# A change to a kernel

A Trainium2 kernel in Tile. Each change is traced through the code before it is run; then its result is given, and at the end why.

## The reference

~~~python
import numpy as np
def setup_inputs():
    batch, n_q_heads, n_kv_heads, seq, head_dim = (8, 8, 2, 1024, 64)
    return {'q': np.random.randn(batch, n_q_heads, seq, head_dim).astype(np.float32) * 0.1, 'k': np.random.randn(batch, n_kv_heads, seq, head_dim).astype(np.float32) * 0.1, 'v': np.random.randn(batch, n_kv_heads, seq, head_dim).astype(np.float32) * 0.1}
def reference(q: np.ndarray, k: np.ndarray, v: np.ndarray) -> np.ndarray:
    n_q_heads = q.shape[1]
    n_kv_heads = k.shape[1]
    heads_per_group = n_q_heads // n_kv_heads
    head_dim = q.shape[-1]
    scale = 1.0 / np.sqrt(head_dim)
    output = np.zeros_like(q)
    for g in range(n_kv_heads):
        q_start = g * heads_per_group
        q_end = q_start + heads_per_group
        q_group = q[:, q_start:q_end, :, :].copy()
        k_group = k[:, g:g + 1, :, :].copy()
        v_group = v[:, g:g + 1, :, :].copy()
        scores = scale * np.matmul(q_group, k_group.transpose(0, 1, 3, 2))
        scores_max = np.max(scores, axis=-1, keepdims=True)
        attn = np.exp(scores - scores_max)
        attn = attn / (np.sum(attn, axis=-1, keepdims=True) + 1e-08)
        output[:, q_start:q_end, :, :] = np.matmul(attn, v_group)
    return output.astype(np.float32)
import numpy as _np_drawn
_drawn = setup_inputs
def setup_inputs():
    _np_drawn.random.seed(158817809)
    return _drawn()
~~~

## The kernel

This version passes the check below.

~~~python
import math
from contextlib import ExitStack
import concourse.bass as bass
import concourse.tile as tile
from concourse import bass_utils, mybir
from concourse._compat import with_exitstack
from concourse.masks import make_identity
CURVE_A, CURVE_B = 0.32988085, -0.33401025
GROUP = 6
POOL_STEP = -1
def make_plan(nj, nkc):
    QK, PV, P1, NORM = 0.216, 0.1225, 0.603, 0.555
    EXP, AND, LINE, PRODUCT = (0.065, 0.4265), (0.20, 0.133), (0.20, 0.133), (0.16, 0.27)
    CHAIN = (AND, LINE, PRODUCT, PRODUCT)
    FROM_PE, FROM_ACT, FROM_DVE, FROM_POOL = 0.26, 0.17, 0.10, 0.15
    LIVE_A, LIVE_D, PENDING, PER_JOB, LEAD, FIRST, AHEAD, FIRST_PV = 30, 6, 10, 2, 4, 4, 0.08, 2.0
    INF = 1e9
    ops = []
    pe = act = dve = 0.0
    a_free, bank, obank_free = [0.0, 0.0], [0.0, 0.0], [0.0, 0.0]
    todo = [list(range(nkc)) for _ in range(nj)]
    taken = [0] * nj
    job_a = job_d = 0
    open_jobs, next_job, rem, obank = [], 0, {}, {}
    open_a = None
    ready, home, uses = {}, {}, {}
    p1q, chainq, normq, cur = [], [], [], []
    live = {"A": 0, "D": 0}
    pending = normed = 0
    a_id = d_id = -1
    def first_free(slots):
        return min(range(len(slots)), key=lambda s: slots[s])
    while normed < nj:
        best = None
        while job_a < nj and not todo[job_a]:
            job_a += 1
        job_d = max(job_d, job_a + (LEAD if job_a >= FIRST else 0))
        while job_d < nj and (taken[job_d] >= PER_JOB or not todo[job_d]):
            job_d += 1
        if job_a < nj:
            t = INF
            if open_a is not None:
                t = max(pe, open_a["t"])
            elif live["A"] < LIVE_A:
                t = max(pe, min(a_free))
            if t < INF:
                best = min(best or (INF,), (t - AHEAD, 1, "qk", 0, t))
        if job_d < nj and job_d <= job_a + LEAD + 1 and pending < PENDING:
            if cur or live["D"] < LIVE_D:
                t = max(pe, min(bank))
                if t < INF:
                    best = min(best or (INF,), (t, 2, "qk", 1, t))
        for i, s in enumerate(open_jobs):
            for c in rem[s]:
                at = max(pe, FIRST_PV, ready.get(s * nkc + c, INF))
                if at < INF:
                    best = min(best or (INF,), (at, 3 + i, "pv", (s, c)))
        if len(open_jobs) < 2 and next_job < nj:
            at = min(ready.get(next_job * nkc + c, INF) for c in range(nkc))
            at = max(pe, FIRST_PV, min(obank_free), at)
            if at < INF:
                best = min(best or (INF,), (at, 3 + len(open_jobs), "open", next_job))
        for q, p, kind in ((normq, 0, "norm"), (p1q, 1, "p1"), (chainq, 2, "chain")):
            if q:
                at = q[0][0]
                if kind != "chain" or q[0][3] != POOL_STEP:
                    at = max(dve, at)
                best = min(best or (INF,), (at, p, kind, 0))
        if cur and job_d >= nj and not p1q:
            best = min(best or (INF,), (dve, 9, "flush", 0))
        t, _, kind, arg = best[:4]
        if kind == "qk":
            t = best[4]
            pe = t + QK
            j = job_d if arg else job_a
            cell = j * nkc + todo[j].pop(0)
            if not arg:
                if open_a is None:
                    slot = first_free(a_free)
                    a_id += 1
                    live["A"] += 1
                    open_a = {"slot": slot, "t": a_free[slot], "cells": []}
                    a_free[slot] = INF
                o = open_a
                ops.append((t, "qk", cell, "A", a_id, o["slot"], len(o["cells"])))
                o["cells"].append(cell)
                home[cell] = ("A", a_id)
                if len(o["cells"]) == 2 or not any(todo[job_a:]):
                    act = max(act, pe + FROM_PE)
                    ops.append((act, "exp", a_id, tuple(o["cells"])))
                    act += EXP[0] + EXP[1] * len(o["cells"])
                    a_free[o["slot"]] = act + FROM_ACT
                    uses[("A", a_id)] = len(o["cells"])
                    for x in o["cells"]:
                        ready[x] = act + FROM_ACT
                    open_a = None
            else:
                taken[j] += 1
                k = first_free(bank)
                bank[k] = INF
                pending += 1
                ops.append((t, "qk", cell, "D", k, 0, 0))
                p1q.append((pe + FROM_PE, cell, k))
        elif kind == "open":
            o = first_free(obank_free)
            obank[arg] = o
            obank_free[o] = INF
            open_jobs.append(arg)
            rem[arg] = list(range(nkc))
            next_job += 1
        elif kind == "pv":
            s, c = arg
            cell = s * nkc + c
            opens = len(rem[s]) == nkc
            rem[s].remove(c)
            done = not rem[s]
            ops.append((t, "pv", s, cell, opens, done, obank[s]))
            pe = t + PV
            h = home[cell]
            uses[h] -= 1
            if not uses[h]:
                live[h[0]] -= 1
            if done:
                open_jobs.remove(s)
                normq.append((pe + FROM_PE, s))
        elif kind == "norm":
            s = normq.pop(0)[1]
            ops.append((t, "norm", s))
            dve = t + NORM
            obank_free[obank[s]] = dve + FROM_DVE
            normed += 1
        elif kind == "p1":
            _, cell, k = p1q.pop(0)
            if not cur:
                d_id += 1
                live["D"] += 1
            ops.append((t, "p1", cell, k, d_id, len(cur)))
            dve = t + P1
            bank[k] = dve + FROM_DVE
            cur.append(cell)
            home[cell] = ("D", d_id)
            if len(cur) == GROUP:
                chainq.append((dve, d_id, cur, 0))
                cur = []
        elif kind == "flush":
            chainq.append((dve, d_id, cur, 0))
            cur = []
        else:
            _, g, cells, step = chainq.pop(0)
            ops.append((t, "chain", g, len(cells), step))
            end = t + CHAIN[step][0] + CHAIN[step][1] * len(cells)
            dve = end if step != POOL_STEP else dve
            if step + 1 < len(CHAIN):
                at = end + FROM_POOL if step == POOL_STEP else end
                at += FROM_DVE if step + 1 == POOL_STEP else 0.0
                chainq.insert(0, (at, g, cells, step + 1))
            else:
                pending -= len(cells)
                uses[("D", g)] = len(cells)
                for x in cells:
                    ready[x] = dve + FROM_DVE
    return sorted(ops, key=lambda o: o[0])
@with_exitstack
def kernel_body(
    ctx: ExitStack,
    tc: tile.TileContext,
    q: bass.AP,
    k: bass.AP,
    v: bass.AP,
    out: bass.AP,
):
    nc = tc.nc
    FP32 = mybir.dt.float32
    BF16 = mybir.dt.bfloat16
    FP16 = mybir.dt.float16
    U16 = mybir.dt.uint16
    AF = mybir.ActivationFunctionType
    ALU = mybir.AluOpType
    SYNC = mybir.DependencyInfo(
        mybir.DependencyClass.Sync, mybir.DependencyReason.DATA
    )
    B, H, S, D = q.shape
    G = k.shape[1]
    HPG = H // G
    NKC = S // 128
    QBS = 512
    HALF = S // 2
    NHC = NKC // 2
    NQS = QBS // 128
    E1 = D + 1
    PIECE = 256
    WARM = 28
    scale = 1.0 / math.sqrt(D)
    bits_scale = 128.0 * scale * math.log2(math.e)
    bits_bias = 128.0 * 127.0
    jobs = [(b, h, side) for b in range(B) for h in range(H) for side in range(2)]
    plan = make_plan(len(jobs), NKC)
    const_pool = ctx.enter_context(tc.tile_pool(name="constp", bufs=1))
    scr_pool = ctx.enter_context(
        tc.tile_pool(name="scr", bufs=6, space=bass.MemoryType.DRAM)
    )
    first_pool = ctx.enter_context(tc.tile_pool(name="firstp", bufs=1))
    qT_pool = ctx.enter_context(tc.tile_pool(name="qTpool", bufs=10))
    kT_pool = ctx.enter_context(tc.tile_pool(name="kTpool", bufs=4))
    pa_pool = ctx.enter_context(tc.tile_pool(name="papool", bufs=30))
    pd_pool = ctx.enter_context(tc.tile_pool(name="pdpool", bufs=6))
    tmp_pool = ctx.enter_context(tc.tile_pool(name="tmppool", bufs=2))
    ostage_pool = ctx.enter_context(tc.tile_pool(name="ostage", bufs=10))
    recip_pool = ctx.enter_context(tc.tile_pool(name="recip", bufs=10))
    def psum_pools(name, n):
        return [
            ctx.enter_context(
                tc.tile_pool(name=f"{name}{i}", bufs=1, space=bass.MemoryType.PSUM)
            )
            for i in range(n)
        ]
    apools, dbanks, obanks = psum_pools("aps", 2), psum_pools("dps", 2), psum_pools("ops", 2)
    ident = const_pool.tile([128, 128], BF16)
    make_identity(nc, ident)
    vsets, ksets = [], []
    for s in range(2):
        vs = const_pool.tile([128, G, NKC, E1], BF16, name=f"vset{s}")
        nc.gpsimd.memset(vs[:, :, :, D], 1.0)
        vsets.append(vs)
        ks = const_pool.tile([128, G, 2, S], BF16, name=f"kset{s}")
        for side in range(2):
            if s == 0:
                nc.vector.memset(ks[(1 - side) * D : (2 - side) * D, :, side, :], 0.0)
        ksets.append(ks)
    qT = {}
    kT = {}
    scratch = {}
    last_score = [None]
    def cast(key, src):
        scr = scr_pool.tile([S * D], BF16, name="scr_" + key[0])
        dma = nc.gpsimd.dma_start(
            out=scr.rearrange("(p f) -> p f", f=1024),
            in_=src.rearrange("(p s) d -> p (s d)", s=1024 // D),
        )
        if last_score[0] is not None:
            tc.add_manual_dep(dma.ins, last_score[0].name, SYNC, reason="pace")
        scratch[key] = scr
    def transpose(key, dst, n):
        rows = slice(n * PIECE, (n + 1) * PIECE)
        src = scratch[key].rearrange("(r c) -> r c", c=2 * D)
        nc.sync.dma_start_transpose(out=dst[:, rows], in_=src[rows, :])
    def transpose_k(b, g, n):
        if n == 0:
            kT[(b, g)] = kT_pool.tile([128, HALF], BF16, name="kT")
        transpose(("k", b, g), kT[(b, g)], n)
    def place_k(b, g, side, parity):
        nc.gpsimd.dma_start(
            out=ksets[b % 2][
                side * D : (side + 1) * D, g, side, parity * HALF : (parity + 1) * HALF
            ],
            in_=kT[(b, g)][parity * D : (parity + 1) * D, :],
        )
    def transpose_q(b, h, n):
        if n == 0:
            qT[(b, h)] = qT_pool.tile([128, HALF], BF16, name="qT")
        transpose(("q", b, h), qT[(b, h)], n)
    def place_v(b, g):
        for two in range(2):
            nc.sync.dma_start(
                out=vsets[b % 2][:, g, two * NHC : (two + 1) * NHC, 0:D],
                in_=scratch[("v", b, g)].rearrange(
                    "(c p two d) -> two p c d", p=128, two=2, d=D
                )[two],
            )
    def first_loads():
        fk = first_pool.tile([128, NHC, 2, D], FP32, name="fk")
        fq = first_pool.tile([128, NHC, 2, D], FP32, name="fq")
        vf = first_pool.tile([128, NHC, 2, D], FP32, name="vf")
        rows = "(c p two) d -> p c two d"
        halves = (slice(0, NHC // 2), slice(NHC // 2, NHC))
        for eng, f, src in ((nc.sync, fk, k[0, 0]), (nc.scalar, fq, q[0, 0])):
            for half in halves:
                eng.dma_start(
                    out=f[:, half], in_=src.rearrange(rows, p=128, two=2)[:, half]
                )
        nc.sync.dma_start(out=vf, in_=v[0, 0].rearrange(rows, p=128, two=2))
        cast(("q", 0, 1), q[0, 1])
        for two in range(2):
            nc.gpsimd.tensor_copy(
                out=vsets[0][:, 0, two * NHC : (two + 1) * NHC, 0:D],
                in_=vf[:, :, two, :],
            )
        for side in range(2):
            nc.gpsimd.memset(ksets[1][(1 - side) * D : (2 - side) * D, :, side, :], 0.0)
        warm = obanks[1].tile([128, 128], FP32, name="ops1")
        for n in range(WARM):
            nc.tensor.matmul(warm, lhsT=ident, rhs=ident, start=True, stop=True)
        hk = first_pool.tile([128, NHC, 3, D], BF16, name="hk")
        hq = first_pool.tile([128, NHC, 2 * D], BF16, name="hq")
        tk = dbanks[0].tile([128, 2, HALF], BF16, name="dps0")
        tq = dbanks[1].tile([128, HALF], BF16, name="dps1")
        qT[(0, 0)] = qT_pool.tile([128, HALF], BF16, name="qT")
        lo, hi = slice(0, D), slice(D, 2 * D)
        def turn_k(w, half):
            for c in range(NHC)[half]:
                nc.tensor.transpose(
                    tk[:, w, c * 128 : (c + 1) * 128],
                    hk[:, c, w : w + 2, :].rearrange("p w d -> p (w d)"),
                    ident,
                )
        def put_k(side, parity, half):
            part = (lo, hi)[side]
            cols = slice(half.start * 128, half.stop * 128)
            nc.vector.tensor_copy(
                out=ksets[0][part, 0, side, parity * HALF : (parity + 1) * HALF][:, cols],
                in_=tk[part, side ^ parity, cols],
            )
        for half in halves:
            nc.vector.tensor_copy(out=hk[:, half, 0:2, :], in_=fk[:, half])
            turn_k(0, half)
            nc.scalar.copy(
                out=hq[:, half], in_=fq[:, half].rearrange("p c two d -> p c (two d)")
            )
            for c in range(NHC)[half]:
                nc.tensor.transpose(tq[:, c * 128 : (c + 1) * 128], hq[:, c, :], ident)
        nc.scalar.copy(out=qT[(0, 0)], in_=tq)
        nc.vector.tensor_copy(out=hk[:, :, 2, :], in_=fk[:, :, 0, :])
        put_k(0, 0, slice(0, NHC))
        turn_k(1, slice(0, NHC))
        put_k(0, 1, slice(0, NHC))
        put_k(1, 0, slice(0, NHC))
        put_k(1, 1, slice(0, NHC))
    p_of = {}
    psum = {}
    groups = {}
    temps = {}
    ops_of = {}
    def score(cell, kind, n, slot, col):
        b, h, side = jobs[cell // NKC]
        c = cell % NKC
        if kind == "A":
            if col == 0:
                psum[("A", n)] = apools[slot].tile([128, 2, QBS], FP32, name=f"aps{slot}")
            dst = psum[("A", n)][:, col, :]
        else:
            dst = psum[cell] = dbanks[n].tile([128, QBS], FP32, name=f"dps{n}")
        last_score[0] = nc.tensor.matmul(
            dst,
            lhsT=ksets[b % 2][:, h // HPG, side, c * 128 : (c + 1) * 128],
            rhs=qT[(b, h)],
            start=True,
            stop=True,
        ).ins
    def exps(n, cells):
        pt = pa_pool.tile([128, 2, QBS], BF16, name="pa")
        m = len(cells)
        nc.scalar.activation(
            out=pt[:, 0:m], in_=psum.pop(("A", n))[:, 0:m], func=AF.Exp, scale=scale
        )
        for col, cell in enumerate(cells):
            p_of[cell] = pt[:, col, :]
    def exp_bits(cell, n, g, slot):
        if slot == 0:
            groups[g] = pd_pool.tile([128, GROUP, QBS], U16, name="pd")
        nc.vector.tensor_scalar(
            out=groups[g][:, slot],
            in0=psum.pop(cell),
            scalar1=bits_scale,
            scalar2=bits_bias,
            op0=ALU.mult,
            op1=ALU.add,
        )
        p_of[cell] = groups[g][:, slot].bitcast(BF16)
    def exp_curve(g, m, step):
        pd = groups[g][:, 0:m]
        if step == 0:
            z = tmp_pool.tile([128, GROUP, QBS], U16, name="z")[:, 0:m]
            temps[g] = [z]
            nc.vector.tensor_scalar(
                out=z, in0=pd, scalar1=0x7F, scalar2=None, op0=ALU.bitwise_and
            )
        elif step == 1:
            y = tmp_pool.tile([128, GROUP, QBS], FP16, name="y")[:, 0:m]
            temps[g].append(y)
            nc.vector.tensor_scalar(
                out=y,
                in0=temps[g][0],
                scalar1=CURVE_A / 128.0,
                scalar2=CURVE_B,
                op0=ALU.mult,
                op1=ALU.add,
            )
        elif step == 2:
            z, y = temps[g]
            nc.vector.tensor_tensor(out=y, in0=z, in1=y, op=ALU.mult)
        else:
            y = temps.pop(g)[1]
            groups.pop(g)
            nc.vector.tensor_tensor(out=pd, in0=pd, in1=y, op=ALU.add)
    def output_mms(s, cell, opens, closes, bk):
        b, h, side = jobs[s]
        c = cell % NKC
        if opens:
            ops_of[s] = obanks[bk].tile([128, NQS, E1], FP32, name=f"ops{bk}")
        for qs in range(NQS):
            nc.tensor.matmul(
                ops_of[s][:, qs, :],
                lhsT=p_of[cell][:, qs * 128 : (qs + 1) * 128],
                rhs=vsets[b % 2][:, h // HPG, c, :],
                start=opens and qs == 0,
                stop=closes and qs == NQS - 1,
            )
        p_of.pop(cell)
    def normalise(s):
        b, h, side = jobs[s]
        o = ops_of.pop(s)
        rec = recip_pool.tile([128, NQS], FP32, name="rec")
        nc.vector.reciprocal(out=rec, in_=o[:, :, D])
        ost = ostage_pool.tile([128, NQS, D], FP32, name="ost")
        nc.vector.tensor_tensor(
            out=ost,
            in0=o[:, :, 0:D],
            in1=rec.unsqueeze(2).to_broadcast([128, NQS, D]),
            op=ALU.mult,
        )
        nc.sync.dma_start(
            out=out[b, h].rearrange("(s p two) d -> two p s d", p=128, two=2)[side],
            in_=ost,
        )
    events = []
    def at(t, f, *args):
        events.append((t, len(events), f, args))
    first_use = {}
    run = {"qk": score, "exp": exps, "p1": exp_bits, "chain": exp_curve,
           "pv": output_mms, "norm": normalise}
    for op in plan:
        if op[1] == "qk":
            first_use.setdefault(op[2] // (2 * NKC), op[0])
        at(op[0], run[op[1]], *op[2:])
    for b in range(B):
        for h in range(H):
            if b == 0 and h == 0:
                continue
            th = first_use[b * H + h]
            if (b, h) != (0, 1):
                at(th - 28.0, cast, ("q", b, h), q[b, h])
            for n in range(HALF // PIECE):
                at(th - 17.0 + n, transpose_q, b, h, n)
            if h % HPG == 0:
                g = h // HPG
                at(th - 38.0, cast, ("k", b, g), k[b, g])
                at(th - 33.0, cast, ("v", b, g), v[b, g])
                for n in range(HALF // PIECE):
                    at(th - 27.0 + n, transpose_k, b, g, n)
                for side in range(2):
                    for parity in range(2):
                        at(th - 13.0, place_k, b, g, side, parity)
                at(th - 15.0, place_v, b, g)
    with tc.manual_schedule():
        first_loads()
        for _, _, f, args in sorted(events, key=lambda e: e[:2]):
            f(*args)
_INS = ['q', 'k', 'v']
_OUTS = [((8, 8, 1024, 64), 'float32')]
def kernel(**inputs):
    import numpy as _np
    import concourse.bacc as _bacc
    import concourse.tile as _tile
    from concourse import mybir as _mybir
    from concourse.bass_utils import run_bass_kernel_spmd as _run
    nc = _bacc.Bacc("TRN2", target_bir_lowering=False, num_devices=1)
    arrays, args = {}, []
    for name in _INS:
        a = _np.ascontiguousarray(inputs[name])
        if a.dtype.kind in "iu":
            a = a.astype(_np.int64)
        arrays[f"in_{name}_dram"] = a
        args.append(nc.dram_tensor(f"in_{name}_dram", a.shape, _mybir.dt.from_np(a.dtype), kind="ExternalInput").ap())
    for i, (shape, dtype) in enumerate(_OUTS):
        dt = _mybir.dt.from_np(_np.dtype(dtype))
        args.append(nc.dram_tensor(f"out_{i}_dram", shape, dt, kind="ExternalOutput").ap())
    with _tile.TileContext(nc) as tc:
        kernel_body(tc, *args)
    r = _run(nc, [arrays], core_ids=[0])
    got = tuple(r.results[0][f"out_{i}_dram"] for i in range(len(_OUTS)))
    return got[0]
~~~

## The check

Each version is built for the chip and then run in the instruction-level simulator with its race detector on. The run must end, and the outputs must be finite and agree with the reference within bounds. A version can fail by a data race, a semaphore race, a deadlock, NaN or inf, wrong values, a read of memory that it has not written, or a refusal by the build. The simulator fills memory that was never written with NaN and refuses most reads of bytes that still belong to an earlier tile. Tile gives a tile its slot at its first write; tiles of one tag take their slots in the order in which the code first writes them, while other ready work may be reordered; a deadlock over slots is found when the kernel is built. The race detector takes semaphore waits and drains, with what follows from them, as order. Queue order serves between TensorE's matmuls and transposes, except in the row-tile case below; on another engine it does not order a compute instruction's write after an earlier compute instruction's read, whatever the distance. It also counts as data races, when nothing orders them, two engines on one PSUM bank and 32-partition quadrant, reads included; two matmuls from different row tiles of one tiling mode into one bank and quadrant; and two Pool instructions in which different Q7 cores both read or both write the same 16 partitions, the cores being counted from each operand's start partition. A wait on an engine's compute instruction covers its earlier compute instructions. Most reads of SBUF or PSUM bytes last written under another tensor's name are refused, padding included.

## Change 1, to the kernel above

~~~diff
--- before.py
+++ after.py
@@ -6,14 +6,14 @@
 from concourse._compat import with_exitstack
 from concourse.masks import make_identity
 CURVE_A, CURVE_B = 0.32988085, -0.33401025
-GROUP = 6
-POOL_STEP = -1
+GROUP = 8
+POOL_STEP = 1
 def make_plan(nj, nkc):
     QK, PV, P1, NORM = 0.216, 0.1225, 0.603, 0.555
-    EXP, AND, LINE, PRODUCT = (0.065, 0.4265), (0.20, 0.133), (0.20, 0.133), (0.16, 0.27)
+    EXP, AND, LINE, PRODUCT = (0.065, 0.4265), (0.20, 0.133), (0.25, 0.43), (0.16, 0.27)
     CHAIN = (AND, LINE, PRODUCT, PRODUCT)
     FROM_PE, FROM_ACT, FROM_DVE, FROM_POOL = 0.26, 0.17, 0.10, 0.15
-    LIVE_A, LIVE_D, PENDING, PER_JOB, LEAD, FIRST, AHEAD, FIRST_PV = 30, 6, 10, 2, 4, 4, 0.08, 2.0
+    LIVE_A, LIVE_D, PENDING, PER_JOB, LEAD, FIRST, AHEAD, FIRST_PV = 30, 5, 16, 2, 6, 4, 0.08, 2.0
     INF = 1e9
     ops = []
     pe = act = dve = 0.0
@@ -203,7 +203,7 @@
     qT_pool = ctx.enter_context(tc.tile_pool(name="qTpool", bufs=10))
     kT_pool = ctx.enter_context(tc.tile_pool(name="kTpool", bufs=4))
     pa_pool = ctx.enter_context(tc.tile_pool(name="papool", bufs=30))
-    pd_pool = ctx.enter_context(tc.tile_pool(name="pdpool", bufs=6))
+    pd_pool = ctx.enter_context(tc.tile_pool(name="pdpool", bufs=5))
     tmp_pool = ctx.enter_context(tc.tile_pool(name="tmppool", bufs=2))
     ostage_pool = ctx.enter_context(tc.tile_pool(name="ostage", bufs=10))
     recip_pool = ctx.enter_context(tc.tile_pool(name="recip", bufs=10))
@@ -377,7 +377,7 @@
         elif step == 1:
             y = tmp_pool.tile([128, GROUP, QBS], FP16, name="y")[:, 0:m]
             temps[g].append(y)
-            nc.vector.tensor_scalar(
+            nc.gpsimd.tensor_scalar(
                 out=y,
                 in0=temps[g][0],
                 scalar1=CURVE_A / 128.0,
~~~

### Trace

1. The hunks.
- `GROUP = 8`, `POOL_STEP = 1`: tags `pd`, `z`, `y` grow to [128, 8, 512]; the plan times chain step 1 as Pool work.
- `LINE`, `LIVE_D` 5, `PENDING` 16, `LEAD` 6: the order of `ops`, and so the `events` order.
- `pd_pool` bufs 6 to 5: slots of tag `pd`.
- Step 1 of `exp_curve` becomes `nc.gpsimd.tensor_scalar`: reads `z` (U16), writes `y` (FP16), both SBUF.

2. Does SBUF hold the larger tiles? Bytes per partition:
- `const_pool`: `ident` 256; `vset` 2·8·65·2 = 2080 twice, 4160; `kset` 2·2·1024·2 = 8192 twice, 16384. Sum 20800.
- `first_pool` (NHC = 4): `fk`, `fq`, `vf` 2048 each, `hk` 1536, `hq` 1024. Sum 8704.
- `qT` 10·1024 = 10240; `kT` 4096; `pa` 30·2048 = 61440.
- `pd` 5·8192 = 40960 (before 6·6144 = 36864); `z` and `y` 2·8192 each, 32768 (before 24576).
- `ost` 10·1024 = 10240; `rec` 16 bytes each, 320 if padded to 32.

The total is 189568, up 12288 from 177280. The Trainium skill, "SBUF — State Buffer", puts usable space near 208 KiB, 212992 bytes. About 23 KB remain, and no PSUM tile changes shape.

3. Is the Pool operand legal? `z` and `y` come from `tmp_pool`, SBUF, so the PSUM ban on GpSimd is not touched. Both span 128 partitions from partition 0, so core k reads and writes 16k to 16k+15 on both. `z` holds 0 to 127, and `y = z·0.002577 − 0.334` lies between −0.334 and −0.007, finite in FP16. Whether Pool accepts U16 in and FP16 out, the Trainium skill does not say; this stays open as a build risk.

4. Is the chain ordered across engines? Step 0 writes `z` on DVE, step 1 reads it on Pool, step 2 `tensor_tensor(out=y, in0=z, in1=y)` reads both on DVE. All are tile accesses, for which Tile places waits. Program order must be 0, 1, 2, 3. `chainq.insert(0, (at, g, cells, step + 1))` queues a step only after its predecessor. For a full group with step 0 at t: end t+1.264, step 1 at t+1.364, end t+5.054, step 2 not before t+5.204. The sort keeps that order. The next group sits behind in `chainq`, so chains never interleave; one `z` and one `y` are live against two slots each.

5. Pool neighbours of the new instruction include the `cast` and `place_k` DMAs, and at start the memsets and `vf` copies. They touch `scr`, `kT`, `kset`, `vset`, `vf`, never `z` or `y`. Two step-1 instructions use different tiles, and a slot is reused only after DVE step 3 has read the old `y`. The cross-core rule finds no pair among the step-1 instructions, whose operands all start at partition 0.

6. Can the pace wait on Pool close a cycle? `cast` waits for `last_score[0]`, a matmul issued earlier in program order. Under `manual_schedule` every data wait points to an earlier instruction, which cannot form a cycle; only a slot wait on a later access, read or write, could.

7. Can `pd` exceed 5 slots? `p1` with `not cur` does `live["D"] += 1` without a test; the test `cur or live["D"] < LIVE_D` stands at the D `qk`. Two cells can be in flight, one per `bank`. With `cur` at 7 and live at 5, cell A and cell B could both be admitted: A closes the group, B opens a sixth. The passing code has the same gap, so the peak must be estimated. D cells are 2 of every 8, so a group covers 4 jobs. A job costs PE 8·0.216 + 8·0.1225 = 2.71 and ACT three pairs at 0.918 = 2.75. With `job_d` at `job_a`+6 or +7, a group opened for job j is last read at the `pv` of job j+3, about 11 jobs later, which gives about three live groups. DVE needs per group 4.82 + 1.26 + 4.64 + 2.22 = 12.9 against about 11, so chains lag; `pending < PENDING` then limits unchained cells to 16, two groups. Lagged groups are read soon after their chain. Start: jobs 0 to 3 have lead 0, then the lead jumps to job 10. Live groups stay near 3 or 4, below the gap.

8. Can the plan stall? `pending` 16 is two full groups, which both reach `chainq`. A partial `cur` grows while `job_d` has cells, and `job_a` likely passes the jobs holding it, since `LIVE_A` 30 allows 60 cells, ten jobs. At the end `flush` sends the remainder with m < 8, sliced `[:, 0:m]` throughout.

9. Does the longer lead outrun the loads? A D score reaches at most 7 jobs ahead, and the second open output job lags little. `place_k` at th−13 for batch b+1 overwrites `kset` of batch b−1, whose last score lies about 16 − 7 − 5 = 4 jobs earlier. `place_v` at th−15 precedes the D score by about 5.5 jobs; with lead 7, `job_a` is then near 16(b+1) − 12.5 = 16b + 3.5. The `pv` work of group 0 of batch b−1 ended at job 16b − 9. For g = 1 the margin is the same, 8 jobs later. A `pv` lag of 12 jobs would be needed, beyond the ten that `LIVE_A` permits. `qT` lives about 17 + 25 time units, some 8 heads, within 10 slots.

10. No fault is certain. Possible, in order: a build refusal of the Pool dtypes, a slot deadlock on `pd` or `qT`. The riskiest new access is the Pool read of `z`, closed by the step order from `chainq.insert(0, ...)` and the tile dependency. The version should pass.

Verdict before the run: it passes the check (chance of passing: 72 in 100).

### Result

The version read memory that it had not written, or went out of bounds.

~~~text
RuntimeError: Attempt to read data for sbuf tensor kset0_109 (id: 8) accessed memory that's partially uninitialized
~~~

## Trying a fix

The message names `kset0` (its 109 and id 8 are likely the builder's numbering) and no slice. `put_k` fills only group 0 of `kset0`, and the memsets only zero halves, so group 1 of batch 0 depends on `place_k`, timed at `first_use` of head 4 less 13. With `LEAD` 6, once `job_a` is 4, `job_d` jumps to 10, which is head 5. Jobs 8 and 9, head 4, can be skipped and left to the exp path. By elimination, a score of heads 5 to 7 stands before `place_k`; `LEAD` 4 jumped to job 8. A repair must time the loads by the earliest use of any head in the group. One `th` serves `cast`, `transpose_k`, `place_k` and `place_v`, in every batch, and keeps `LEAD`.

~~~diff
--- before.py
+++ after.py
@@ -444,4 +444,5 @@
             if h % HPG == 0:
                 g = h // HPG
+                th = min(first_use[x] for x in range(b * H + h, b * H + h + HPG))
                 at(th - 38.0, cast, ("k", b, g), k[b, g])
                 at(th - 33.0, cast, ("v", b, g), v[b, g])
~~~

Every score of a group now follows its four `place_k` calls by 13 plan units, so Tile sees the writes first. No tile grows. Loads move only earlier; for a later batch they still follow the scores of two batches before by an estimated several jobs. The first message came from a run, so the build had accepted the Pool step and the slots. What remains is a slot order shifted by earlier loads, or a second fault behind the first. Chance of passing: 86 in 100.

The patched version passed the check.

The run confirms that timing the group's loads from its earliest head cures the fault with the whole change kept; the patched version was not run on a chip. The `scr` and `kT` tiles may be filled sooner. The "must" in "A repair must time the loads by the earliest use" is too strict: a larger offset that sorted `place_k` before every score of its group would order them too. `transpose_q` needs no such change, being timed per head. "Every score of a group now follows its four `place_k` calls" leaves out group 0 of batch 0, which `put_k` fills.

## Why change 1 failed

The rule comes from the code: under `manual_schedule` instructions are traced in sorted `events` order, so a `place_k` must sort before every score that reads its group. Jobs 4 to 7 hold 24 to 32 A cells, 11.0 to 14.7 units of ACT time alone at 0.918 a pair, against 13 of lead. That range straddles the lead, so the patched run, and not this estimate, settles the order. A chip would be harmed too: those scores would use as keys whatever bytes SBUF then held.

The trace in hindsight. Step 9 asked "Does the longer lead outrun the loads?" and for `place_k` tested only whether it overwrites keys of batch b−1 still in use. It never tested whether `place_k` precedes the first read.

Step 7 held the deciding fact, "the lead jumps to job 10", and used it only to count `pd` slots. Mapping job 10 through `jobs` gives head 5, group 1, while `if h % HPG == 0` times the key load from head 4. Setting that against `th - 13.0` would have exposed the thin margin.

Step 7's "jobs 0 to 3 have lead 0" holds only for the floor of `job_d`: `job_d <= job_a + LEAD + 1` already lets D run up to 7 jobs ahead.

The byte sums of step 2 and the chain times of step 4 recount correctly. The risks ranked in step 10 did not occur: the patched version keeps the Pool instruction and five `pd` slots. Step 10 was false in calling the Pool read of `z` the riskiest access and in concluding "The version should pass": the read that failed was a score's read of `kset0`.

To carry over. When a change alters a planner's look-ahead, list which consumer of each shared load now comes first, at start-up jumps above all. Check that the load sorts before that earliest reader, whichever head it is timed from.
